# A change to a kernel

A Trainium2 kernel in Tile. Each change is traced through the code before it is run; then its result is given, and at the end why.

## The inputs

From the reference program:

~~~python
D_MODEL = 1024
BATCH = 1
SEQ = 512
DEPTH = 2
BLOCK = 128
HEAD_DIM = 64
N_BRANCH = 4
BRANCH_WIDTH = 512
EPS = 1e-6
A_HEADS = 8
IDX_HEADS = 8
IDX_DIM = 32
TOPK_MAX = 256
B_GROUPS = ((128, 1), (512, 4), (2048, 16))
B_HEADS = 8
C_HEADS = 8
C_NOPE = 64
C_ROPE = 32
C_V = 64
C_Q_LORA = 256
C_KV_LORA = 128
ROPE_THETA = 10000.0
D_HEADS = 8
D_KV_HEADS = 2
D_WINDOW = 128
NUM_BUCKETS = 32
MAX_DISTANCE = 2048
N_BIAS_HEADS = A_HEADS + len(B_GROUPS) * B_HEADS + D_HEADS
A_SIZES = (A_HEADS * HEAD_DIM, A_HEADS * HEAD_DIM, A_HEADS * HEAD_DIM, BRANCH_WIDTH,
           IDX_HEADS * IDX_DIM, IDX_DIM, IDX_HEADS)
B_SIZES = (len(B_GROUPS) * B_HEADS * HEAD_DIM,) * 3 + (BRANCH_WIDTH,)
C_SIZES = (C_Q_LORA, C_KV_LORA, C_ROPE, BRANCH_WIDTH)
D_SIZES = (D_HEADS * HEAD_DIM, D_KV_HEADS * HEAD_DIM, D_KV_HEADS * HEAD_DIM, BRANCH_WIDTH)
GATE_SIZES = (D_MODEL,) * N_BRANCH
IN_GROUPS = (A_SIZES, B_SIZES, C_SIZES, D_SIZES, GATE_SIZES)
def setup_inputs(seed: int = 0) -> dict:
    key = jax.random.key(seed)
    ks = jax.random.split(key, 16)
    f32 = jnp.float32
    def normal(k, shape, scale):
        return jax.random.normal(k, shape, f32) * scale
    def gain(k, shape):
        return 1.0 + 0.05 * jax.random.normal(k, shape, f32)
    return {
        'x': normal(ks[0], (BATCH, SEQ, D_MODEL), 1.0),
        'norm_gain': gain(ks[1], (DEPTH, D_MODEL)),
        'w_in': normal(ks[2], (DEPTH, D_MODEL, N_IN), D_MODEL ** -0.5),
        'qk_gain_a': gain(ks[3], (DEPTH, 2, HEAD_DIM)),
        'qk_gain_b': gain(ks[4], (DEPTH, 2, HEAD_DIM)),
        'qk_gain_c': gain(ks[5], (DEPTH, 2, C_NOPE + C_ROPE)),
        'qk_gain_d': gain(ks[6], (DEPTH, 2, HEAD_DIM)),
        'c_q_gain': gain(ks[7], (DEPTH, C_Q_LORA)),
        'c_kv_gain': gain(ks[8], (DEPTH, C_KV_LORA)),
        'w_q_b': normal(ks[9], (DEPTH, C_Q_LORA, C_HEADS * (C_NOPE + C_ROPE)), C_Q_LORA ** -0.5),
        'w_kv_b': normal(ks[10], (DEPTH, C_KV_LORA, C_HEADS * (C_NOPE + C_V)), C_KV_LORA ** -0.5),
        'sinks': normal(ks[11], (DEPTH, D_HEADS), 0.5),
        'rel_bias': normal(ks[12], (NUM_BUCKETS, N_BIAS_HEADS), 0.1),
        'w_branch': normal(ks[13], (DEPTH, N_BRANCH, BRANCH_WIDTH, D_MODEL), BRANCH_WIDTH ** -0.5),
        'w_out': normal(ks[14], (DEPTH, D_MODEL, D_MODEL), D_MODEL ** -0.5),
    }
def setup_inputs(seed=0):
    import zlib
    import numpy as np
    out = dict(_drawn_inputs(seed))
    spreads = {}
    factors = {'norm_gain': 2.729,
     'qk_gain_a': 8.0,
     'qk_gain_b': 8.0,
     'qk_gain_c': 8.0,
     'qk_gain_d': 8.0,
     'c_q_gain': 8.0,
     'c_kv_gain': 8.0,
     'sinks': 8.0,
     'rel_bias': 4.858}
    for name, (base, spread) in spreads.items():
        noise = np.random.default_rng([zlib.crc32(name.encode()), seed]).standard_normal(out[name].shape)
        drawn = base * np.exp(spread * noise) if base else spread * noise
        out[name] = jnp.asarray(drawn.astype(out[name].dtype))
    for name, factor in factors.items():
        out[name] = (out[name] * factor).astype(out[name].dtype)
    return out
~~~

## The kernel

This version passes the check below. Parts that the changes do not touch are left out, as marked.

~~~python
import math
from contextlib import ExitStack, nullcontext
import numpy as np
import concourse.bass as bass
import concourse.tile as tile
from concourse import mybir
F32 = mybir.dt.float32
F32R = mybir.dt.float32r
BF = mybir.dt.bfloat16
I32 = mybir.dt.int32
AF = mybir.ActivationFunctionType
OP = mybir.AluOpType
# ... lines 13 to 15 left out
D = 1024
S = 512
KT = D // 128
NT = S // 128
EPS = 1e-6
NEG = -1e30
BIG = 3e38
# ... lines 23 to 29 left out
OFF_G = OFF_D + 1280
Z_OFF = (OFF_A + 1536, OFF_B + 4608, OFF_C + 416, OFF_D + 768)
SEG_A = SEG_C = 0
SEG_D, SEG_G0, SEG_G1, SEG_G2 = 640, 1024, 1408, 1664
SEG_LEN = 1920
SEG_W = {SEG_A: 640, SEG_D: 384, SEG_G0: 384, SEG_G1: 256, SEG_G2: 256}
C_ROW = 40
PK = 160
R_CQ, R_CQS, R_CK, R_CKS = 27, 59, 91, 123
# ... lines 39 to 48 stand in the diff
         "ew": 24, "wd": 24, "wt": 24, "mn": 8, "tot": 8}
FIXED = {"w": 2048, "wr": 1024, "M": 2048, "xn": 8192, "rp": 8, **SMALL}
FIXED_F32 = ("wr", "M", *SMALL)
FIXED_F32R = ("w", "xn", "rp")
def chunk_cols(job):
    kind = job[0]
    r = np.arange
    if kind == "idx":
        return np.concatenate([OFF_A + 2048 + r(296), OFF_C + 384 + r(32)])
    if kind == "cin":
        return OFF_C + r(384)
    if kind == "pair":
        br, p = job[1], job[2]
        if br == BR_A:
# ... lines 63 to 73 left out
    kind = job[0]
    if kind in ("idx", "cin", "pair", "qk2", "d0", "d1"):
# ... lines 76 to 102 left out
def plan():
# ... lines 104 to 106 left out
        for _ in range(min(n, len(merges))):
            m = merges.pop(0)
            w.append(m)
    for i, br in enumerate(ORDER):
# ... lines 111 to 119 left out
        for p in range(4):
            if br == BR_B:
                for g in range(3):
# ... lines 123 to 126 left out
                    fill(next(n))
                w += [("mix", p)]
                continue
            if br == BR_D:
                w += [("z", br, p), ("attD", p)]
            elif br == BR_A:
                w += [("pair", br, p), ("z", br, p), ("attA", p)]
            else:
                if p % 2 == 0:
                    w += [("cq", p // 2)]
                w += [("ckv", p), ("z", br, p), ("attC", p)]
            fill(next(n))
            w += [("y", br, p)]
            if i < 3 and ORDER[i + 1] == BR_C and p == CIN_AT:
                w += [("cin",)]
        if i < 3:
            merges += [("merge", br, j) for j in range(8)]
# ... lines 144 to 153 left out
XLOAD = 2
MASK_POOL = 1
BOTH = (0, 1, 0, 0)
SQ_POOL = 7
NORM_AT = 7
PV64 = 1
D0_AT = 3
GAIN_POOL = 1
CLS_POOL = 0
# ... lines 163 to 168 stand in the diff
    table, off = [], 0
    for job in JOBS:
        for s in job_slots(job):
            n = sum(len(c) for _, _, c in s)
            table.append((job, s, off, n))
            off += n
    return table, off
SLOTS, WTOT = slot_table()
def t5_bucket(d):
    d = np.maximum(d, 0)
    logd = np.log(np.maximum(d, 1).astype(np.float32) / np.float32(16))
    large = 16 + (logd / np.float32(math.log(2048 / 16)) * np.float32(16)).astype(np.int32)
    return np.where(d < 16, d, np.minimum(large, 31))
def bias_onehot():
    oh = np.zeros((33, SEG_LEN), np.float32)
# ... lines 184 to 193 left out
    seg(SEG_G1, 256, 4 * (127 - u), 127 - u >= 0)
    seg(SEG_G2, 256, 4 * (127 - u), (127 - u >= 0) & ((127 - u) % 4 == 0))
    return oh
def rope_tables():
    half = 16
    freq = np.float32(10000.0) ** (-np.arange(half, dtype=np.float32) / np.float32(half))
    ang = np.arange(S, dtype=np.float32)[:, None] * freq[None, :].astype(np.float32)
    c, s = np.cos(ang).astype(np.float32), np.sin(ang).astype(np.float32)
    cos = np.concatenate([c, c], 1).reshape(NT, 128, 32).transpose(1, 0, 2)
# ... lines 203 to 209 stand in the diff
                sel[b + 2 * g + h, g, h * 64:(h + 1) * 64] = 1.0
    return sel
def build(ctx, tc, A, depth=2, dump=None):
    nc = tc.nc
    pe, ve, ac, gp, sy = nc.tensor, nc.vector, nc.scalar, nc.gpsimd, nc.sync
    cp = ctx.enter_context(tc.tile_pool(name="const", bufs=1))
    sp = ctx.enter_context(tc.tile_pool(name="sb", bufs=1))
    pp = ctx.enter_context(tc.tile_pool(name="ps", bufs=1, space=PSUM))
    dp = ctx.enter_context(tc.tile_pool(name="dr", bufs=1, space=DRAM))
# ... lines 219 to 226 left out
    def T(shape, dt, tag, pool=None):
        uid[0] += 1
        if tag in ring:
            slots = ring[tag]
            slots[0] += 1
            v = slots[1][(slots[0] - 1) % BUFS[tag]]
            if len(shape) == 2:
                return v
            names = "abcdefg"[:len(shape) - 1]
            return v.rearrange(f"p ({' '.join(names)}) -> p {' '.join(names)}",
                               **{x: m for x, m in zip(names[1:], shape[2:])})
        return (pool or sp).tile(shape, dt, name=f"{tag}_{uid[0]}", tag=tag, bufs=BUFS[tag])
    def ps_acc():
        return T([128, 512], F32, "acc", pp)
    def ps_s():
        return T([128, 512], F32, "S", pp)
    def ps_t(dt=F32):
        return T([128, 512], dt, "T", pp)
    def ps_o():
        return T([128, 512], F32, "T", pp)
    mm = pe.matmul
    def m_tiles():
        return [T([128, KT // 2, S], F32, "M") for _ in range(2)]
    cbuf = cp.tile([128, 3172 + fixed_size(FIXED_F32)], F32, name="cbuf")
    cbufr = cp.tile([128, 1152 + fixed_size(FIXED_F32R)], F32R, name="cbufr")
    fixed(cbuf, 3172, FIXED_F32)
    fixed(cbufr, 1152, FIXED_F32R)
    xt = m_tiles()
# ... lines 255 to 262 stand in the diff
    ve.memset(mhalf, -0.5)
    ac.activation(mhalf[:, :1], mhalf[:, :1], AF.Copy)
    gdram = dp.tile([C_ROW + 1, SEG_LEN], F32, name="gdram")
    def late_consts():
        with tc.issue_after(wdma[0].ins):
            sy.dma_start(idf, A["ident"])
# ... lines 269 to 275 stand in the diff
        sy.dma_start(rb, A["relb"])
        rhl = T([128, 1024], F32R, "qk")[:33, :2 * (C_ROW + 1)].rearrange("p (e c) -> p e c", e=2)
        ve.tensor_copy(rhl[:, 0], rb)
        ve.tensor_tensor(rhl[:, 1], rb, rhl[:, 0], op=OP.subtract)
        for i in range(4):
            oh = T([128, 512], F32, "tmp")[:33, :480]
            sy.dma_start(oh, A["onehot"][:, i * 480:(i + 1) * 480])
            ohr = T([128, 1024], F32R, "qk")[:33, :480]
            ac.copy(ohr, oh)
            o = ps_t()
            for e in range(2):
                mm(o[:C_ROW + 1, :480], rhl[:, e], ohr, start=e == 0, stop=e == 1)
            gs = T([128, 512], F32, "th")[:C_ROW + 1, :480]
            ve.tensor_copy(gs, o[:C_ROW + 1, :480])
            sy.dma_start(gdram[:, i * 480:(i + 1) * 480], gs)
    def load_bias(row, seg, n):
        b = T([128, 512], F32, "bias")[:, :n]
        g = gdram[row:row + 1, seg:seg + SEG_W[seg]]
        with tc.issue_after(wdma[0].ins):
# ... lines 295 to 297 left out
    def rsqrt(eng, r, ss, n, scale, eps=EPS):
        y = T([128, 8], F32, "nx")[:, :n]
        ins = eng.tensor_scalar(y, ss, scale, eps, op0=OP.mult, op1=OP.add)
        gp.tensor_tensor(r, y, mhalf[:, :n], op=OP.pow)
        return ins
    def layer(l, xt):
# ... lines 304 to 313 left out
        def next_slot(job, pin=lambda ins: ins):
# ... lines 315 to 317 left out
            raw = T([128, 1024], F32, "wr")[:, :n]
            wdma[0] = pin(sy.dma_start(raw, wbase[l, :, off:off + n]))
            hl = T([128, 2, 1024], F32R, "w")
            h, lo = hl[:, 0, :n], hl[:, 1, :n]
            pin(ac.copy(h, raw))
            lcnt[0] += LO_POOL.get(job[0], 0)
            e = ve
            if lcnt[0] >= 1:
                lcnt[0] -= 1
                e = gp
            pin(e.tensor_tensor(lo, raw, h, op=OP.subtract))
# ... lines 329 to 337 stand in the diff
                src = xt[kt // 4][:, kt % 4]
                g = pk[:, kt:kt + 1]
                pin(ac.activation(xg[kt][:, 0], src, AF.Copy, scale=g))
                last[1] = pin(ve.scalar_tensor_tensor(xg[kt][:, 1], src, g, xg[kt][:, 0], op0=OP.mult, op1=OP.subtract))
            def square(kt):
                src = xt[kt // 4][:, kt % 4]
                if kt == 0:
                    pin(ac.activation(sqa, src, AF.Square))
                else:
                    sq = T([128, 512], F32, "sq")
                    last[0] = pin(ac.activation(sq, src, AF.Square))
                    pin((gp if l == 0 and kt < SQ_POOL else ve).tensor_tensor(sqa, sqa, sq, op=OP.add))
            def load(k0, n):
                if l == 0:
                    pin(sy.dma_start(xt[k0 // 4][:, k0 % 4:k0 % 4 + n], A["xT"][:, k0:k0 + n]))
            load(0, 1)
            for i in range(4):
                if l == 0:
# ... lines 356 to 359 left out
                    slots.append(next_slot(("idx",), pin))
# ... lines 361 to 369 left out
            else:
                slots = [next_slot(("idx",)) for _ in range(4)]
            return xg, sqa, slots
        pin = tc.keep_in_program_order if l == 0 else lambda ins: ins
        last = [None, None]
        xg, sqa, idx_slots = gain_parts()
# ... lines 376 to 386 left out
        ve.tensor_tensor(rl, r2, rh, op=OP.subtract)
        dg = T([128, 2, 512], F32R, "dg")
# ... lines 389 to 407 left out
        def t_bank(slots, w, t, x=None):
            x = x or [xhl[:, :, kt] for kt in range(KT)]
            o = ps_acc()
            ts = slice(t * 128, (t + 1) * 128)
            for kt in range(KT):
                h, lo = slots[kt // 2]
                a = (kt % 2) * w
                xs = [x[kt][:, e, ts] for e in range(2)]
                mm(o[:, :w], xs[0], h[:, a:a + w], start=kt == 0, stop=False)
                mm(o[:, :w], xs[0], lo[:, a:a + w], start=False, stop=False)
                mm(o[:, :w], xs[1], h[:, a:a + w], start=False, stop=kt == KT - 1)
            return o
        def t_banks(slots, w, x):
            os = [ps_acc() for _ in range(NT)]
            for kt in range(KT):
                h, lo = slots[kt // 2]
                a = (kt % 2) * w
                for t, o in enumerate(os):
                    ts = slice(t * 128, (t + 1) * 128)
                    with tc.issue_after(norm_mm.ins) if kt >= NORM_AT else nullcontext():
                        mm(o[:, :w], x[kt][:, 0, ts], h[:, a:a + w], start=kt == 0, stop=False)
                        mm(o[:, :w], x[kt][:, 0, ts], lo[:, a:a + w], start=False, stop=False)
                        mm(o[:, :w], x[kt][:, 1, ts], h[:, a:a + w], start=False, stop=kt == KT - 1)
            return os
        def f_bank(parts, mh, ml, w=S):
            o = ps_acc()
            n = len(parts)
            for kt, (h, lo) in enumerate(parts):
                mm(o[:, :w], h, mh[kt], start=kt == 0, stop=False)
                mm(o[:, :w], h, ml[kt], start=False, stop=False)
                mm(o[:, :w], lo, mh[kt], start=False, stop=kt == n - 1)
            return o
        xhs = [xh[:, kt] for kt in range(KT)]
        xls = [xl[:, kt] for kt in range(KT)]
        def split_ps(hi, lo, src, scale=None):
            if scale is None:
                ac.copy(hi, src)
                ve.tensor_tensor(lo, src, hi, op=OP.subtract)
            else:
                ac.activation(hi, src, AF.Copy, scale=scale)
                ve.scalar_tensor_tensor(lo, src, scale, hi, op0=OP.mult, op1=OP.subtract)
        def u4():
# ... lines 450 to 457 stand in the diff
            env["d0"] = []
            for i in range(4):
                with ExitStack() as es:
                    if l == 0:
                        for j in last if i >= D0_AT else last[:2]:
                            es.enter_context(tc.issue_after(j.ins))
                    env["d0"].append(next_slot(("d0",)))
            for t in range(NT):
                o = evac(banks[t], 328, r2[:, t:t + 1])
                gp.tensor_copy(iw[:, t], o[:, 288:296])
                gp.tensor_copy(cpe[:, t], o[:, 296:328])
                kb = o[:, None, 256:288].to_broadcast([128, 2, 32])
                ac.copy(ikx[:, t, 0], kb)
                ve.tensor_tensor(ikx[:, t, 1], kb, ikx[:, t, 0], op=OP.subtract)
                if t == 0:
                    continue
                iqxx = T([128, 8, 2, 2, 32], F32R, "qk")
                for hh in range(2):
                    iqx = iqxx[:, 4 * hh:4 * hh + 4]
                    qb = o[:, hh * 128:hh * 128 + 128].rearrange("p (h d) -> p h d", h=4)
                    qb = qb[:, :, None, :].to_broadcast([128, 4, 2, 32])
                    ac.copy(iqx[:, :, :, 0, :], qb)
                    ve.tensor_tensor(iqx[:, :, :, 1, :], qb, iqx[:, :, :, 0, :], op=OP.subtract)
                    p = ps_t(F32R)
                    for h in range(4):
                        pe.transpose(p[:, h * 128:(h + 1) * 128], iqx[:, h], idr)
# ... lines 484 to 491 stand in the diff
            p = ps_t(F32R)
            for t in range(NT):
                pe.transpose(p[:, t * 128:(t + 1) * 128], ikx[:, t], idr)
            ac.copy(ikT, p)
            sc = [cbuf[:, a:a + n] for a, n in ((1440, 256), (1696, 384), (2080, 512))]
            for qb in range(1, NT):
                n = (qb + 1) * 128
                s0 = sc[qb - 1][:, :n]
                for h in range(8):
                    p = ps_s()
                    mm(p[:, :n], iqT[h][:, qb * 128:(qb + 1) * 128], ikT[:, :n], start=True, stop=True)
                    rl = T([128, 512], F32, "P")
                    ac.activation(rl[:, :n], p[:, :n], AF.Relu)
                    if h == 0:
                        ve.tensor_scalar(s0, rl[:, :n], iw[:, qb, 0:1], None, op0=OP.mult)
                    else:
                        ve.scalar_tensor_tensor(s0, rl[:, :n], iw[:, qb, h:h + 1], s0, op0=OP.mult, op1=OP.add)
                gp.affine_select(s0[:, n - 128:], s0[:, n - 128:], pattern=[[-1, 128]], compare_op=OP.is_ge, fill=NEG,
                                 base=0, channel_multiplier=1)
            return sc
        def topk_rounds(sc, notsel):
            for qb in range(1, NT):
                n = (qb + 1) * 128
                wk = sc[qb - 1][:, :n]
                for i in range(TOPK // 8):
                    mx = T([128, 8], F32, "mx")
                    ve.max(mx, wk)
                    ve.match_replace(wk, mx, wk, -BIG)
                    if i == TOPK // 8 - 1:
                        ve.tensor_scalar(notsel[qb - 1][:, :n], wk, -BIG, NEG, op0=OP.not_equal, op1=OP.mult)
                    yield
        def topk_after(ins, n=1):
            with tc.issue_after(ins.ins):
                for _ in range(n):
                    next(env["topk"], None)
        def evac(o, n, scale=1.0):
            raw = T([128, 512], F32, "raw")[:, :n]
# ... lines 529 to 533 left out
        def norm_heads(o, n, scale=1.0):
            o = evac(o, n * 64, scale)
            sq = T([128, 512], F32, "ssq")[:, :n * 64]
# ... lines 537 to 541 left out
            qn = T([128, 512], F32, "qh")[:, :n * 64].rearrange("p (h d) -> p h d", h=n)
            ins = ve.tensor_tensor(qn, o.rearrange("p (h d) -> p h d", h=n), r[:, :, None].to_broadcast([128, n, 64]),
                                   op=OP.mult)
            return qn, ins
        def heads_out(dst, qns, h0, gain=None, perm=False):
# ... lines 547 to 567 left out
        def do_pair(job):
            br = job[1]
# ... lines 570 to 574 left out
            for t in range(NT):
# ... lines 576 to 578 left out
                qn, last = norm_heads(o, 4)
# ... lines 580 to 586 left out
        def do_qk2(job):
            slots = [next_slot(job) for _ in range(4)]
            qns = []
            for t in range(NT):
                qn, last = norm_heads(t_bank(slots, 512, t), 8)
# ... lines 592 to 594 left out
        def do_dilated(job, qns):
# ... lines 596 to 610 left out
            pv = p.rearrange("p (t h d) -> p t h d", t=NT, h=2)
            split_ps(vv[:, :, :, 0:64], vv[:, :, :, 64:128], pv)
            return uq, ks, vv
        def do_d():
# ... lines 615 to 619 left out
            for t in range(NT):
                o = t_bank(slots, 384, t, x=xg)
                r = r2[:, t:t + 1]
                qn, last = norm_heads(o, 4, r)
# ... lines 624 to 636 left out
        def do_cin():
            slots = [next_slot(("cin",)) for _ in range(4)]
            cx = [T([128, 8 * 128], F32, "PT").rearrange("p (t d) -> p t d", t=NT), T([128, 1024], F32, "qk")[:, :NT * 128].rearrange("p (t d) -> p t d", t=NT)]
            for t in range(NT):
                o = evac(t_bank(slots, 384, t), 384)
                sq = T([128, 512], F32, "ssq")[:, :384]
# ... lines 643 to 652 left out
            cT = [[x[:, e] for x in cTt] for e in range(2)]
# ... lines 654 to 682 left out
        def do_cq(p, cT):
            h, lo = next_slot(("cq", p))
            qcs = []
            for t in range(NT):
# ... lines 687 to 689 left out
                ts = slice(t * 128, (t + 1) * 128)
# ... lines 691 to 697 left out
                sq = T([128, 512], F32, "ssq")[:, :384]
# ... lines 699 to 710 left out
        def do_cpair(p, cT, qcs):
# ... lines 712 to 714 left out
            for t in range(NT):
                if t % 2 == 0:
                    kc = T([128, 512], F32, "kc").rearrange("p (t h d) -> p t h d", t=2, h=2)[..., :96]
                ts = slice(t * 128, (t + 1) * 128)
                o = ps_acc()
                mm(o[:, :256], cT[0][2][:, ts], h[:, :256], start=True, stop=False)
                mm(o[:, :256], cT[0][2][:, ts], lo[:, :256], start=False, stop=False)
                mm(o[:, :256], cT[1][2][:, ts], h[:, :256], start=False, stop=True)
                split_ps(vv[:, t, :, 0:64], vv[:, t, :, 64:128], o[:, 128:256].rearrange("p (h d) -> p h d", h=2))
                o = evac(o, 128)
                sq = T([128, 512], F32, "ssq")[:, :128]
                ac.activation(sq, o, AF.Square)
                ss = T([128, 8], F32, "nss")[:, :2]
                ve.tensor_reduce(ss, sq.rearrange("p (h d) -> p h d", h=2), axis=AX.X, op=OP.add)
                gp.tensor_tensor(ss, ss, kpe[:, t, 32:33].to_broadcast([128, 2]), op=OP.add)
                r = T([128, 8], F32, "nr")[:, :2]
                rsqrt(gp, r, ss, 2, 1.0 / 96)
                ve.tensor_tensor(kc[:, t % 2, :, 0:64], o.rearrange("p (h d) -> p h d", h=2),
                                 r[:, :, None].to_broadcast([128, 2, 64]), op=OP.mult)
                gp.tensor_tensor(kc[:, t % 2, :, 64:96], kpe[:, t, None, 0:32].to_broadcast([128, 2, 32]),
                                 r[:, :, None].to_broadcast([128, 2, 32]), op=OP.mult)
                if t % 2 == 0:
                    continue
                hf = t // 2
                cs = slice(hf * 256, hf * 256 + 256)
                for u, x, i0, g in ((uq, qcs[hf], 2 * (p % 2), None), (uk, kc, 0, par[:96, 3:4])):
                    pt = ps_t()
                    for i in range(2):
                        for j in range(2):
                            pe.transpose(pt[:96, (2 * i + j) * 128:(2 * i + j + 1) * 128], x[:, j, i0 + i], idf)
                    for i in range(2):
                        split_ps(u[i][:96, 0, cs], u[i][:96, 1, cs], pt[:96, i * 256:(i + 1) * 256], g)
            return uq, uk, vv
        STEPS = {
            "full": [[(0, 0, 0, 1), (128, 1, 0, 2)], [(0, 2, 0, 3)], [(0, 3, 0, 4)]],
            "band": [[(0, 0, 0, 1), (128, 1, 0, 2)], [(0, 2, 1, 2), (256, 3, 2, 2)]],
            "class": [[(0, 0, 0, 1), (128, 1, 1, 1), (256, 2, 2, 1), (384, 3, 3, 1)]],
        }
        def scores(kind, step, qk, bias, nm, den, mask, sink, both):
            s = ps_s()
            o = 0
# ... lines 756 to 773 stand in the diff
                sa, sb = src[qb]
                if kind == "full":
                    bs = bias[:, 512 - n:512]
                    if mask is not None and qb > 0:
                        bm = T([128, 512], F32, "bm")[:, :n]
                        (gp if MASK_POOL else ve).tensor_tensor(bm, bs, mask(qb, n), op=OP.add)
                        bs = bm
                else:
                    bs = bias[:, 256 - n:256]
                if sb is not None:
                    bm = T([128, 512], F32, "bm")[:, :n]
                    ve.tensor_tensor(bm, sb, bs, op=OP.add)
                    bs = bm
                ve.tensor_tensor_reduce(p[:, off:off + n], sa, bs, op0=OP.add, op1=OP.min,
                                        scale=-1.0, scalar=BIG if sink is None else sink[1],
                                        accum_out=nm[:, qb:qb + 1])
                ac.activation(p[:, off:off + n], p[:, off:off + n], AF.Exp, bias=nm[:, qb:qb + 1], scale=-1.0,
                              accum_out=den[:, qb:qb + 1])
            return p
        def norm_p(step, p, nm, den, sink):
            q0, q1 = step[0][1], step[-1][1] + 1
            if sink is not None:
                es = T([128, 4], F32, "es")
                ac.activation(es[:, q0:q1], nm[:, q0:q1], AF.Exp, bias=sink[0], scale=1.0)
                ve.tensor_tensor(den[:, q0:q1], den[:, q0:q1], es[:, q0:q1], op=OP.add)
            rd = T([128, 4], F32, "rd")
            ve.reciprocal(rd[:, q0:q1], den[:, q0:q1])
# ... lines 801 to 848 stand in the diff
                            q0 = (2 * hf + e) * 128
                            n = (2 - e) * 128
                            ops = [(0, 128, ph), (0, 128, pl)]
# ... lines 852 to 879 stand in the diff
                return ac.copy(nat_view(dst[a:a + 64], perm), perm_view(o[:64], perm))
            tmp = T([128, 512], F32, "tmp")
            ac.copy(tmp[a:a + 64], o[b:b + 64])
            return ve.tensor_tensor(dst[a:a + 64], o[a:a + 64], tmp[a:a + 64], op=OP.add)
        def do_z(n, p):
            h, lo = next_slot(("z", n, p))
            o = f_bank([(h[:, k * 128:(k + 1) * 128], lo[:, k * 128:(k + 1) * 128]) for k in range(KT)], xhs, xls)
            th = T([128, 512], F32, "th")
            ac.activation(th, o, AF.Tanh, scale=0.5)
            sz = T([128, 512], F32, "sz")
            ve.scalar_tensor_tensor(sz, th, 1.0, o, op0=OP.add, op1=OP.mult)
            return sz
        def y_out(y):
            yy = T([128, 2, 512], F32R, "y")
            ac.copy(yy[:, 0], y)
# ... lines 895 to 897 left out
        def do_merge(n, ft, ys):
            slots = [next_slot(("merge", n, ft)) for _ in range(2)]
# ... lines 900 to 903 left out
            th = T([128, 512], F32, "th")
            ac.activation(th, g, AF.Tanh, scale=0.5)
            o = f_bank([part(8 + j) for j in range(4)], [y[0] for y in ys], [y[1] for y in ys])
            if ft // 4 not in merged:
                merged[ft // 4] = T([128, KT // 2, S], F32, "M")
            m = merged[ft // 4][:, ft % 4]
            if ft not in started:
                started.add(ft)
                ve.scalar_tensor_tensor(m, th, 1.0, o, op0=OP.add, op1=OP.mult)
            else:
                tm = T([128, 512], F32, "tmp")
                ve.scalar_tensor_tensor(tm, th, 1.0, o, op0=OP.add, op1=OP.mult)
                ve.tensor_tensor(m, m, tm, op=OP.add)
        def head_stack(uq, ks, h, hk=None):
            k = ks[h if hk is None else hk]
            def f(qb, k0, n):
                q = uq[:, h, qb * 128:(qb + 1) * 128]
                return [(q, k[:, e, k0:k0 + n]) for e in range(2)]
            def both(qb):
                return [(uq[:, h, qb * 128:(qb + 1) * 128], k[:, :, qb * 128:(qb + 1) * 128])]
# ... lines 924 to 934 stand in the diff
            nm, den = nat[:, :, :, 0, :], nat[:, :, :, 1, :]
            mn = T([128, NT, 2], F32, "mn")
            ve.tensor_tensor(mn, nm[:, 0], nm[:, 1], op=OP.min)
            ve.tensor_tensor(mn, mn, nm[:, 2], op=OP.min)
            ew = T([128, 3, NT, 2], F32, "ew")
            for g in range(3):
                ve.tensor_tensor(ew[:, g], mn, nm[:, g], op=OP.subtract)
            ac.activation(ew, ew, AF.Exp)
            wd = T([128, 3, NT, 2], F32, "wd")
            for g in range(3):
                ve.tensor_tensor(wd[:, g], ew[:, g], den[:, g], op=OP.mult)
            tot = T([128, NT, 2], F32, "tot")
            ve.tensor_tensor(tot, wd[:, 0], wd[:, 1], op=OP.add)
            ve.tensor_tensor(tot, tot, wd[:, 2], op=OP.add)
# ... lines 949 to 952 left out
            pt = ps_s()
            for t in range(NT):
                pe.transpose(pt[:6, t * 128:(t + 1) * 128], wt[:, t].rearrange("p g h -> p (g h)"), idf)
            ac.copy(wrow[0:6], pt[:6])
            ve.tensor_tensor(wrow[32:38], pt[:6], wrow[0:6], op=OP.subtract)
            s = T([128, 512], F32, "s")
            for g in range(3):
                o = ps_s()
                mm(o, sel[:, g], wrow, start=True, stop=True)
                if g == 0:
                    ve.tensor_tensor(s, o, sg[0], op=OP.mult)
                else:
                    ve.tensor_tensor(sg[g], o, sg[g], op=OP.mult)
                    ve.tensor_tensor(s, s, sg[g], op=OP.add)
            return s
        ys = [[None] * 4 for _ in range(4)]
# ... lines 969 to 971 left out
        for w in PLAN:
# ... lines 973 to 990 left out
            elif kind == "attB":
                p, g = w[1:]
                uq, ks, vv = env["pair"]
                if g == 0:
                    stt_ = T([128, 3, NT, 2, 2], F32, "st")
                    nat = T([128, 3, NT, 2, 2], F32, "nat")
                    env["nat", p], env["sg", p] = nat, [T([128, 512], F32, "G") for _ in range(3)]
                dst = stt_ if g else nat
# ... lines 999 to 1002 left out
                if g:
                    sd = T([128, 16], F32, "sd", dp)
                    sy.dma_start(sd, stt_[:, g].rearrange("p t a h -> p (t a h)"))
                    sv = sd.rearrange("p (t e) -> (p t) e", e=4).rearrange("(t j) e -> j t e", j=128)
# ... lines 1007 to 1012 left out
            elif kind == "cin":
                cT = do_cin()
# ... lines 1015 to 1018 left out
            elif kind == "attC":
# ... lines 1020 to 1022 left out
                def qk_c(h):
                    def f(qb, k0, n):
                        q = [uq[h][:96, e, qb * 128:(qb + 1) * 128] for e in range(2)]
                        k = [uk[h][:96, e, k0:k0 + n] for e in range(2)]
                        return [(q[0], k[0]), (q[0], k[1]), (q[1], k[0])]
                    def both(qb):
                        ts = slice(qb * 128, (qb + 1) * 128)
                        return [(uq[h][:96, 0, ts], uk[h][:96, :, ts]), (uq[h][:96, 1, ts], uk[h][:96, 0, ts])]
# ... lines 1031 to 1035 left out
            elif kind == "attA":
# ... lines 1037 to 1039 left out
                att_pair(BR_A, "full", p, lambda h: head_stack(uq, ks, h), lambda h: lambda kb: vv[:, kb, h],
                         lambda h: load_bias(2 * p + h, SEG_A, 512), True, False, s, st("nm"), st("den"),
                         mask=lambda h: lambda qb, n: notsel[qb - 1][:, :n])
# ... lines 1043 to 1045 left out
            elif kind == "attD":
# ... lines 1047 to 1049 left out
                last = att_pair(BR_D, "band", p, lambda h: head_stack(uqs[p], ks, h, p // 2), lambda h: lambda kb: vv[:, kb, p // 2],
                         lambda h: load_bias(32 + 2 * p + h, SEG_D, 256), True, False, s, st("nm"), st("den"),
                         sink=lambda h: (pk[:, 19 + 2 * p + h:20 + 2 * p + h], nsink[:, 2 * p + h:2 * p + h + 1]))
# ... lines 1053 to 1069 left out
            elif kind == "out":
                ft = w[1]
                h, lo = next_slot(w)
                xr = T([128, 512], F32, "xr")
# ... lines 1074 to 1078 left out
                xn = T([128, 512], F32, "tmp") if xnew is None else xnew[ft // 4][:, ft % 4]
# ... lines 1080 to 1083 left out
    for l in range(1, depth):
        xsrc.append(dp.tile([128, KT, S], F32, name=f"x{l}"))
    for l in range(depth):
        xt = layer(l, xt)
def host_arrays(inp, depth=2):
# ... lines 1089 to 1092 left out
    for l in range(depth):
        src = {"w_in": g["w_in"][l], "w_q_b": g["w_q_b"][l], "w_kv_b": g["w_kv_b"][l], "w_out": g["w_out"][l]}
# ... lines 1095 to 1106 left out
        for i, nm in enumerate(("qk_gain_a", "qk_gain_b", "qk_gain_d")):
# ... lines 1108 to 1139 left out
~~~

## The check

Each version is built for the chip and then run in the instruction-level simulator with its race detector on. The run must end, and the outputs must be finite and agree with the reference within bounds. A version can fail by a data race, a semaphore race, a deadlock, NaN or inf, wrong values, a read of memory that it has not written, or a refusal by the build. The simulator fills memory that was never written with NaN and refuses most reads of bytes that still belong to an earlier tile. Tile gives a tile its slot at its first write; tiles of one tag take their slots in the order in which the code first writes them, while other ready work may be reordered; a deadlock over slots is found when the kernel is built. The race detector takes semaphore waits and drains, with what follows from them, as order. Queue order serves between TensorE's matmuls and transposes, except in the row-tile case below; on another engine it does not order a compute instruction's write after an earlier compute instruction's read, whatever the distance. It also counts as data races, when nothing orders them, two engines on one PSUM bank and 32-partition quadrant, reads included; two matmuls from different row tiles of one tiling mode into one bank and quadrant; and two Pool instructions in which different Q7 cores both read or both write the same 16 partitions, the cores being counted from each operand's start partition. A wait on an engine's compute instruction covers its earlier compute instructions. Most reads of SBUF or PSUM bytes last written under another tensor's name are refused, padding included.

## Change 1, to the kernel above

~~~diff
--- before.py
+++ after.py
@@ -39,10 +39,10 @@
 BR_A, BR_B, BR_C, BR_D = range(4)
 BUFS = {
     "acc": 4, "S": 3, "T": 5,
-    "M": 2, "xn": 1, "U4": 8, "y": 4, "G": 6, "cT": 4, "wr": 3, "w": 6, "PT": 2, "P": 5, "bias": 3,
-    "s": 3, "tmp": 2, "th": 3, "sz": 3, "ssq": 2, "qn": 2, "qh": 6, "qk": 3, "nx": 6, "nss": 3, "nr": 5,
-    "ikT": 1, "iq": 1, "raw": 4, "sq": 2, "dg": 1, "rp": 2, "xr": 3, "mx": 4,
-    "nm": 5, "den": 5, "es": 2, "rd": 3, "st": 1, "nat": 3, "sd": 4,
+    "M": 2, "xn": 1, "U4": 8, "y": 4, "G": 6, "cT": 4, "wr": 2, "w": 5, "PT": 4, "P": 6, "bias": 3,
+    "s": 3, "tmp": 2, "th": 3, "sz": 3, "ssq": 2, "qn": 2, "qh": 6, "qk": 3, "nx": 8, "nss": 4, "nr": 8,
+    "ikT": 1, "iq": 2, "raw": 5, "sq": 2, "dg": 1, "rp": 2, "xr": 3, "mx": 4,
+    "nm": 8, "den": 8, "es": 4, "rd": 6, "st": 1, "nat": 3, "sd": 4,
     "cq": 2, "kc": 2, "bm": 5, "mn": 2, "ew": 2, "wd": 2, "tot": 2, "wt": 2,
 }
 SMALL = {"nx": 8, "nss": 8, "nr": 8, "mx": 8, "nm": 4, "den": 4, "es": 4, "rd": 4, "st": 48, "nat": 48,
@@ -163,6 +163,7 @@
 TOPK_D = 0
 TOPK_ATTD = 0
 TOPK_B = (1, 1, 1, 1)
+AHEAD = 3
 PLAN = plan()
 JOBS = [w for w in PLAN if w[0] in ("idx", "pair", "qk2", "v", "z", "merge", "out", "cin", "cq", "ckv", "d0", "d1")]
 def slot_table():
@@ -203,7 +204,7 @@
     sin = np.concatenate([-s, s], 1).reshape(NT, 128, 32).transpose(1, 0, 2)
     return np.ascontiguousarray(np.stack([cos, sin], 1))
 def selectors():
-    sel = np.zeros((38, 3, 128), np.float32)
+    sel = np.zeros((128, 3, 128), np.float32)
     for b in (0, 32):
         for g in range(3):
             for h in range(2):
@@ -255,8 +256,8 @@
     idf, ones, mhalf = cbuf[:, 0:128], cbuf[:, 128:256], cbuf[:, 256:264]
     rope = cbuf[:, 264:520].rearrange("p (i t d) -> p i t d", i=2, t=NT)
     onesr = cbufr[:, 1024:1152]
-    idr, wrow = cbufr[:, 0:128], cbufr[:38, 128:640]
-    sel = cbufr[:38, 640:1024].rearrange("p (g c) -> p g c", g=3)
+    idr, wrow = cbufr[:, 0:128], cbufr[:, 128:640]
+    sel = cbufr[:, 640:1024].rearrange("p (g c) -> p g c", g=3)
     ve.memset(ones, 1.0)
     ve.tensor_copy(onesr, ones)
     ve.memset(wrow.bitcast(F32), 0.0)
@@ -269,7 +270,7 @@
         ve.tensor_copy(idr, idf)
     def later_consts():
         sy.dma_start(rope, A["rope"])
-        sf = T([128, 512], F32, "ssq")[:, :384][:38].rearrange("p (g c) -> p g c", g=3)
+        sf = T([128, 512], F32, "ssq")[:, :384].rearrange("p (g c) -> p g c", g=3)
         sy.dma_start(sf, A["sel"])
         ve.tensor_copy(sel, sf)
         rb = T([128, 512], F32, "qn")[:, :256][:33, :C_ROW + 1]
@@ -329,9 +330,7 @@
             return h, lo
         def gain_parts():
             xg = [T([128, 2, 512], F32R, "y") for _ in range(4)]
-            for i in range(2):
-                b = T([128, 2, 1024], F32R, "PT")
-                xg += [b[:, :, j * 512:(j + 1) * 512] for j in range(2)]
+            xg += [T([128, 2, 512], F32R, "PT") for _ in range(4)]
             sqa = T([128, 512], F32, "s")
             slots = []
             def parts(kt):
@@ -450,8 +449,8 @@
             return T([128, 2, 512], F32R, "U4")
         env = {}
         def do_idx():
-            iqx_ = T([128, KT // 2, S], F32R, "iq")
-            iqT = [T([128, 512], F32R, "G") for _ in range(4)] + [iqx_[:, h] for h in range(4)]
+            iqx_ = [T([128, 2, S], F32R, "iq") for _ in range(2)]
+            iqT = [T([128, 512], F32R, "G") for _ in range(4)] + [iqx_[h // 2][:, h % 2] for h in range(4)]
             ikT = T([128, 512], F32R, "ikT")
             ikx = T([128, 2 * NT, 2, 2, 32], F32R, "qk")[:, :NT]
             banks = t_banks(idx_slots, 328, xg)
@@ -484,8 +483,8 @@
                     ts = slice(t * 128, (t + 1) * 128)
                     pv = p.rearrange("p (h q) -> p h q", h=4)
                     if hh:
-                        ac.copy(iqx_[:, 0:2, ts], pv[:, 0:2])
-                        ve.tensor_copy(iqx_[:, 2:4, ts], pv[:, 2:4])
+                        ac.copy(iqx_[0][:, :, ts], pv[:, 0:2])
+                        ve.tensor_copy(iqx_[1][:, :, ts], pv[:, 2:4])
                     else:
                         for h in range(4):
                             (ac.copy if h < 2 else ve.tensor_copy)(iqT[h][:, ts], pv[:, h])
@@ -756,18 +755,14 @@
             src = {}
             for off, qb, k0, nk in step:
                 n = nk * 128
-                if nk == 1 and both:
-                    ops = qk.both(qb)
-                    for i, (a, b) in enumerate(ops):
-                        mm(s[:, o:o + (256 if i == 0 else 128)], a, b, start=i == 0, stop=i == len(ops) - 1)
-                    src[qb] = s[:, o:o + 128], s[:, o + 128:o + 256]
-                    o += 256
-                else:
-                    ops = qk(qb, k0 * 128, n)
-                    for i, (a, b) in enumerate(ops):
-                        mm(s[:, o:o + n], a, b, start=i == 0, stop=i == len(ops) - 1)
-                    src[qb] = s[:, o:o + n], None
-                    o += n
+                one = nk == 1 and both
+                ops = qk.both(qb) if one else qk(qb, k0 * 128, n)
+                for i, (a, b) in enumerate(ops):
+                    w = n if not one else 256 if i == 0 else 128
+                    yield
+                    env["mm"] = mm(s[:, o:o + w], a, b, start=i == 0, stop=i == len(ops) - 1)
+                src[qb] = (s[:, o:o + 128], s[:, o + 128:o + 256]) if one else (s[:, o:o + n], None)
+                o += 256 if one else n
             p = T([128, 512], F32, "P")
             for off, qb, k0, nk in step:
                 n = nk * 128
@@ -801,48 +796,70 @@
             for off, qb, k0, nk in step:
                 gp.tensor_scalar(p[:, off:off + nk * 128], p[:, off:off + nk * 128], rd[:, qb:qb + 1], 0.0,
                                  op0=OP.mult, op1=OP.add)
-        def attend(kind, qk, v, bias, nm, den, norm, both, mask=None, sink=None):
-            o = ph = pl = None
-            for step in STEPS[kind]:
-                if kind == "class":
-                    p = T([128, 512], F32, "P")
-                    for i in range(2):
-                        s = ps_s()
-                        for j in range(2):
-                            mm(s[:, j * 256:(j + 1) * 256], *qk.both(2 * i + j)[0], start=True, stop=True)
-                        sv = s.rearrange("p (j e k) -> p j e k", j=2, e=2)
-                        sb = T([128, 512], F32, "bm")[:, :256].rearrange("p (j k) -> p j k", j=2)
-                        (gp if CLS_POOL else ve).tensor_tensor(sb, sv[:, :, 1], bias[:, None, 0:128].to_broadcast([128, 2, 128]),
-                                         op=OP.add)
-                        for j in range(2):
-                            qb = 2 * i + j
-                            pv = p[:, qb * 128:(qb + 1) * 128]
-                            ve.tensor_tensor_reduce(pv, sv[:, j, 0], sb[:, j], op0=OP.add, op1=OP.min, scale=-1.0,
-                                                    scalar=BIG, accum_out=nm[:, qb:qb + 1])
-                            ac.activation(pv, pv, AF.Exp, bias=nm[:, qb:qb + 1], scale=-1.0,
-                                          accum_out=den[:, qb:qb + 1])
+        def class_scores(qk, bias, nm, den):
+            p = T([128, 512], F32, "P")
+            for i in range(2):
+                s = ps_s()
+                for j in range(2):
+                    yield
+                    env["mm"] = mm(s[:, j * 256:(j + 1) * 256], *qk.both(2 * i + j)[0], start=True, stop=True)
+                sv = s.rearrange("p (j e k) -> p j e k", j=2, e=2)
+                sb = T([128, 512], F32, "bm")[:, :256].rearrange("p (j k) -> p j k", j=2)
+                (gp if CLS_POOL else ve).tensor_tensor(sb, sv[:, :, 1], bias[:, None, 0:128].to_broadcast([128, 2, 128]),
+                                                       op=OP.add)
+                for j in range(2):
+                    qb = 2 * i + j
+                    pv = p[:, qb * 128:(qb + 1) * 128]
+                    ve.tensor_tensor_reduce(pv, sv[:, j, 0], sb[:, j], op0=OP.add, op1=OP.min, scale=-1.0,
+                                            scalar=BIG, accum_out=nm[:, qb:qb + 1])
+                    ac.activation(pv, pv, AF.Exp, bias=nm[:, qb:qb + 1], scale=-1.0,
+                                  accum_out=den[:, qb:qb + 1])
+            return p
+        class Head:
+            def __init__(self, kind, qk, v, bias, nm, den, norm, both, mask=None, sink=None):
+                self.kind, self.qk, self.v, self.bias, self.nm, self.den = kind, qk, v, bias, nm, den
+                self.norm, self.both, self.mask, self.sink = norm, both, mask, sink
+                self.o = self.ph = self.pl = None
+                self.p = {}
+            def scores(self, step):
+                if self.kind == "class":
+                    p = yield from class_scores(self.qk, self.bias, self.nm, self.den)
                 else:
-                    p = scores(kind, step, qk, bias, nm, den, mask, sink, both)
-                if norm:
-                    norm_p(step, p, nm, den, sink)
+                    p = yield from scores(self.kind, step, self.qk, self.bias, self.nm, self.den, self.mask, self.sink,
+                                          self.both)
+                if self.norm:
+                    norm_p(step, p, self.nm, self.den, self.sink)
+                self.p[step[0]] = p
+            def turn(self, step, between):
+                kind, p = self.kind, self.p.pop(step[0])
                 if kind != "full" and step is STEPS[kind][0] or kind == "full" and step[-1][1] in (1, 2):
                     nb = {"band": 8, "class": 4, "full": 4 * step[-1][1]}[kind]
-                    phl = T([128, 2, nb * 128], F32R, "PT")
-                    ph, pl = phl[:, 0], phl[:, 1]
+                    self.ph, self.pl = [T([128, nb * 128], F32R, "PT") for _ in range(2)]
                 pt = ps_t()
                 blocks = [(qb, k0 + j) for off, qb, k0, nk in step for j in range(nk)]
+                behind = None
                 for i in range(len(blocks)):
-                    pe.transpose(pt[:, i * 128:(i + 1) * 128], p[:, i * 128:(i + 1) * 128], idf)
+                    with tc.issue_after(behind.ins) if behind is not None else nullcontext():
+                        t = pe.transpose(pt[:, i * 128:(i + 1) * 128], p[:, i * 128:(i + 1) * 128], idf)
+                    if i < len(blocks) - 1:
+                        behind = between(t)
                 if kind == "full":
                     i = 0
                     for off, qb, k0, nk in step:
                         src = pt[:, i * 128:(i + nk) * 128].rearrange("p (k q) -> p k q", k=nk)
-                        hh = ph.rearrange("p (k e q) -> p k e q", e=2, q=128)[:, :nk, qb % 2]
-                        ll = pl.rearrange("p (k e q) -> p k e q", e=2, q=128)[:, :nk, qb % 2]
+                        hh = self.ph.rearrange("p (k e q) -> p k e q", e=2, q=128)[:, :nk, qb % 2]
+                        ll = self.pl.rearrange("p (k e q) -> p k e q", e=2, q=128)[:, :nk, qb % 2]
                         split_ps(hh, ll, src)
                         i += nk
+                else:
+                    b0 = 0 if step[0][1] == 0 else 3
+                    n = len(blocks) * 128
+                    split_ps(self.ph[:, b0 * 128:b0 * 128 + n], self.pl[:, b0 * 128:b0 * 128 + n], pt[:, :n])
+            def values(self, step):
+                kind, v, ph, pl = self.kind, self.v, self.ph, self.pl
+                if kind == "full":
                     if step[-1][1] % 2:
-                        o = o or ps_o()
+                        o = self.o = self.o or ps_o()
                         hf = step[-1][1] // 2
                         for kb in range(2 * hf + 2):
                             e = int(kb == 2 * hf + 1)
@@ -852,28 +869,28 @@
                             if e and PV64:
                                 ops = [(0, 64, ph), (0, 64, pl), (64, 128, ph)]
                             for i, (a, b, x) in enumerate(ops):
-                                mm(o[:b - a, q0:q0 + n], v(kb)[:, a:b], x[:, (2 * kb + e) * 128:(2 * kb + 2) * 128],
-                                   start=kb == 0 and i == 0, stop=bool(e) and i == len(ops) - 1, skip_group_check=True)
-                else:
-                    b0 = 0 if step[0][1] == 0 else 3
-                    n = len(blocks) * 128
-                    split_ps(ph[:, b0 * 128:b0 * 128 + n], pl[:, b0 * 128:b0 * 128 + n], pt[:, :n])
-            if kind != "full":
-                o = ps_o()
-                for kb in range(NT):
-                    if kind == "class":
-                        c = slice(kb * 128, kb * 128 + 128)
-                        for i, (a, x) in enumerate(((0, ph), (0, pl), (64, ph))):
-                            mm(o[:64, c], v(kb)[:, a:a + 64], x[:, c], start=i == 0, stop=i == 2)
-                        continue
-                    b0, n = 2 * kb, (2 if kb < 3 else 1) * 128
-                    ops = [(0, 128, ph), (0, 128, pl)]
-                    if kb == 3 and PV64:
-                        ops = [(0, 64, ph), (0, 64, pl), (64, 128, ph)]
-                    for i, (a, b, x) in enumerate(ops):
-                        mm(o[:b - a, kb * 128:kb * 128 + n], v(kb)[:, a:b], x[:, b0 * 128:b0 * 128 + n],
-                           start=kb == 0 and i == 0, stop=kb == NT - 1 and i == len(ops) - 1, skip_group_check=True)
-            return o
+                                yield
+                                env["mm"] = mm(o[:b - a, q0:q0 + n], v(kb)[:, a:b], x[:, (2 * kb + e) * 128:(2 * kb + 2) * 128],
+                                               start=kb == 0 and i == 0, stop=bool(e) and i == len(ops) - 1,
+                                               skip_group_check=True)
+                elif step is STEPS[kind][-1]:
+                    o = self.o = ps_o()
+                    for kb in range(NT):
+                        if kind == "class":
+                            c = slice(kb * 128, kb * 128 + 128)
+                            for i, (a, x) in enumerate(((0, ph), (0, pl), (64, ph))):
+                                yield
+                                env["mm"] = mm(o[:64, c], v(kb)[:, a:a + 64], x[:, c], start=i == 0, stop=i == 2)
+                            continue
+                        b0, n = 2 * kb, (2 if kb < 3 else 1) * 128
+                        ops = [(0, 128, ph), (0, 128, pl)]
+                        if kb == 3 and PV64:
+                            ops = [(0, 64, ph), (0, 64, pl), (64, 128, ph)]
+                        for i, (a, b, x) in enumerate(ops):
+                            yield
+                            env["mm"] = mm(o[:b - a, kb * 128:kb * 128 + n], v(kb)[:, a:b], x[:, b0 * 128:b0 * 128 + n],
+                                           start=kb == 0 and i == 0, stop=kb == NT - 1 and i == len(ops) - 1,
+                                           skip_group_check=True)
         def o_sum(dst, o, h, perm):
             a, b = (0, 64) if h == 0 else (64, 0)
             if perm:
@@ -924,11 +941,46 @@
             f.both = both
             return f
         def att_pair(br, kind, p, qk, v, bias, norm, perm, dst, nm, den, **kw):
-            for h in range(2):
-                extra = {k: f(h) for k, f in kw.items()}
-                o = attend(kind, qk(h), v(h), bias(h), nm(h), den(h), norm, BOTH[br], **extra)
-                last = o_sum(dst, o, h, perm)
-            return last
+            heads = {}
+            units = [(h, step) for h in range(2) for step in STEPS[kind]]
+            last = [None]
+            def scores_of(i):
+                h, step = units[i]
+                if h not in heads:
+                    heads[h] = Head(kind, qk(h), v(h), bias(h), nm(h), den(h), norm, BOTH[br],
+                                    **{k: f(h) for k, f in kw.items()})
+                yield from heads[h].scores(step)
+            def values_of(i):
+                h, step = units[i]
+                yield from heads[h].values(step)
+                if step is STEPS[kind][-1]:
+                    last[0] = o_sum(dst, heads[h].o, h, perm)
+            def step_on(work):
+                while work:
+                    env["mm"] = None
+                    try:
+                        next(work[0])
+                    except StopIteration:
+                        work.pop(0)
+                    if env["mm"] is not None:
+                        return env["mm"]
+            work = []
+            for i in range(min(AHEAD, len(units))):
+                for _ in scores_of(i):
+                    pass
+            for i, (h, step) in enumerate(units):
+                if i + AHEAD < len(units):
+                    work.append(scores_of(i + AHEAD))
+                def between(t):
+                    with tc.issue_after(t.ins):
+                        return step_on(work)
+                heads[h].turn(step, between)
+                while work:
+                    step_on(work)
+                work.append(values_of(i))
+            while work:
+                step_on(work)
+            return last[0]
         def st(tag):
             return lambda h: T([128, NT], F32, tag)
         def mix(p, nat, sg):
~~~

### Trace

1. The diff, hunk by hunk:
   - `BUFS`: `wr` 3→2, `w` 6→5, `PT` 2→4, `P` 5→6, `iq` 1→2, `raw` 4→5, and more slots for `nx`, `nss`, `nr`, `nm`, `den`, `es`, `rd`.
   - `AHEAD = 3` is added.
   - `selectors`, `wrow`, `sel` and `sf` go from 38 to 128 partitions.
   - `gain_parts`: four `PT` tiles of [128,2,512] replace two of [128,2,1024].
   - `do_idx`: two `iq` tiles of [128,2,512] replace one of [128,4,512].
   - `scores`: becomes a generator that yields before each matmul into its `S` bank. `class_scores` is split out the same way.
   - `attend`: becomes class `Head` with `scores`, `turn`, `values`. `ph` and `pl` become separate `PT` tiles held on the object.
   - `att_pair`: scores run three units ahead, and queued matmuls are placed between transposes with `tc.issue_after`.

2. Space. `PT` was 2 × 8192 = 16384 bytes per partition and is now 4 × 4096 = 16384. `iq` was 8192 and is 2 × 4096. `P` and `raw` add 2048 each. `w` gives back 8192 (2048 elements of 4 bytes) and `wr` gives back 4096. The small tags add a few hundred bytes. The printed net is a decrease, so no space refusal comes from these lines.

3. 128-row selectors. The product `mm(o, sel[:, g], wrow, ...)` now contracts over 128 partitions. Who writes rows 38..127? `ve.memset(wrow.bitcast(F32), 0.0)` now covers all 128 rows of `wrow`. `sel` is written in full by `ve.tensor_copy(sel, sf)`, with `sf` loaded from `A["sel"]`, whose host table is zero outside rows `b + 2*g + h`. Zero times zero adds nothing, and the writes `wrow[0:6]` and `wrow[32:38]` start at quadrants as before. This closes.

4. `w` and `wr` rings. `T` returns fixed slots in turn, so a live slot would be overwritten if more than five `w` slots were taken before the first is used. The index job takes four, and `t_banks(idx_slots, ...)` is traced before the four `d0` slots are taken. `do_qk2` and `do_cin` take four, `do_merge` two. Each `wr` slot is read by the copy and the subtraction traced right after its DMA. The start of `do_d` is left out, so its exact use of `d0` cannot be traced; nothing printed needs a sixth slot.

5. `gain_parts` and `do_idx`. `xg` has four `y` and four `PT` tiles, eight in all, indexed `[kt][:, 0]` and `[:, 1]`. `iqT[4+h]` is `iqx_[h // 2][:, h % 2]`: h = 0,1 in tile 0 and h = 2,3 in tile 1. The copies `pv[:, 0:2]` and `pv[:, 2:4]` go to those same tiles. Correct.

6. `S` and `P` slots in the pipeline. Before the loop, units 0, 1, 2 have their scores traced: three `P` tiles alive. During turn 0 unit 3's scores are made: four alive, against six slots. Each `S` tile is read by the reductions traced right after its matmuls, so a later `S` write waits only on earlier work. The `issue_after` edges run t0 → mm → t1 → mm, all forward in trace order. No cycle shows here.

7. PSUM groups. Interleaving puts a score matmul in an `S` bank between transposes into a `T` bank and value matmuls into another `T` bank. Two live tiles never share a bank, so one group's `start` does not clear another's bits; the Trainium skill's PSUM page limits that clearing to the written bank and its quadrants. This closes.

8. The new `ph`/`pl` state. `turn` writes `self.ph, self.pl = [T(...) for _ in range(2)]` under its condition, and `values` reads `kind, v, ph, pl = self.kind, self.v, self.ph, self.pl`. When does that read execute? `values` is a generator, so its body starts at its first `next`, not at `work.append(values_of(i))`.

9. Trips for `"band"`. Its units are h0s0, h0s1, h1s0, h1s1. A new pair is made only where `step is STEPS[kind][0]`. `values` for h0s0 begins during turn h0s1, does nothing since the step is not the last, and ends. `values` for h0s1 begins during turn h1s0, on head 0's object, whose fields head 1 does not touch. Correct. `"class"` has one step per head, so each `values` reads its own object too, with the last run by the final `while work`.

10. Trips for `"full"`, used by `attA`. The last query blocks of the steps are 1, 2, 3. A new pair is made where `step[-1][1] in (1, 2)`, that is at s0 (`nb` = 4) and s1 (`nb` = 8).
    - i = 0 (h0s0): `turn` creates pair X of 512 columns, transposes blocks (0,0), (1,0), (1,1), and `split_ps` fills X. `scores_of(3)` is drained. Then `work.append(values_of(0))`, not started.
    - i = 1 (h0s1): `scores_of(4)` is appended behind it. `turn` runs its allocation first, as `step[-1][1]` = 2, and sets `self.ph, self.pl` to pair Y of 1024 columns. The first transpose follows, then `between(t)`, as 0 < 3 − 1. `step_on` calls `next(work[0])`, which is `values_of(0)`.
    - `values` for h0s0 now starts and takes `self.ph`, which is Y.

11. Does that generator read anything for s0? `step[-1][1] % 2` is 1, so yes: `hf` = 0, `kb` runs over 0 and 1. The first matmul has `x` = `ph`, columns 0:256 of Y. The first write of Y is in `split_ps(hh, ll, src)` of turn h0s1, traced after its three transposes and their two `between` calls. So the first matmul placed there reads Y with no earlier write. Pair X, holding the needed probabilities, is never read.

12. Could anything start `values_of(0)` before the reassignment? After turn 0, `while work: step_on(work)` precedes the append, and the next statement that steps `work` is inside turn 1. Nothing in between advances it. The old code ran the value matmuls within the same step's iteration, so its local `ph` was still X. The suspicion stands, and is independent of schedule.

13. Remaining trips. i = 2 (h0s2) makes no pair, and its `values`, started in turn h1s0, reads head 0's Y, which by then has blocks of qb 2 and 3. That is right. i = 4 (h1s1) repeats the fault of i = 1. If stale data were accepted, query blocks 0 and 1 would be wrong as well. Other consumers of `heads`, such as `last[0]`, are set by `o_sum` after the last step and are fine.

14. Weighing. The rings, the selectors, the banks and the slot counts close on printed lines. The late binding of `self.ph` is certain in every `"full"` pair: value matmuls of step 0 read the `PT` tiles of step 1 before any write. Since a tile gets its slot at its first write, a build-time complaint or slot deadlock is a smaller possibility. Wrong values would be the later symptom if the read were let through. The forecast is failure as a read of a tile never written.

Verdict before the run: it reads memory that it has not written, or goes out of bounds (chance of passing: 3 in 100).

### Result

The version read memory that it had not written, or went out of bounds.

~~~text
RuntimeError: Attempt to read data for sbuf tensor PT_522_2050 (id: 238) accessed memory that's potentially conflicting with
  - PT_411_1696 (line 239, 
~~~

## Trying a fix

Steps 10 and 11 found this. PT_522_2050 is the tile being read, likely step 0's late-bound pair Y, not yet written; PT_411_1696, at line 239, is the other tile on those bytes. The message is cut after that line number. `values` needs the pair bound in its own `turn`.

~~~diff
--- before.py
+++ after.py
@@ -821,5 +821,5 @@
                 self.norm, self.both, self.mask, self.sink = norm, both, mask, sink
                 self.o = self.ph = self.pl = None
-                self.p = {}
+                self.p, self.hl = {}, {}
             def scores(self, step):
                 if self.kind == "class":
@@ -837,4 +837,5 @@
                     self.ph, self.pl = [T([128, nb * 128], F32R, "PT") for _ in range(2)]
                 pt = ps_t()
+                self.hl[step[0]] = self.ph, self.pl
                 blocks = [(qb, k0 + j) for off, qb, k0, nk in step for j in range(nk)]
                 behind = None
@@ -857,5 +858,6 @@
                     split_ps(self.ph[:, b0 * 128:b0 * 128 + n], self.pl[:, b0 * 128:b0 * 128 + n], pt[:, :n])
             def values(self, step):
-                kind, v, ph, pl = self.kind, self.v, self.ph, self.pl
+                kind, v = self.kind, self.v
+                ph, pl = self.hl.pop(step[0])
                 if kind == "full":
                     if step[-1][1] % 2:
~~~

Each step's `turn` records its pair before any later step can replace it, so `values` for step 0 reads X, which `split_ps` has filled. Steps 1 and 2 still share Y. X and Y take the four `PT` slots, and the next head's pair waits for X's value matmuls, already traced. No bytes are added. The remaining risk is a second fault in the interleaving or in left-out lines, hidden by the early stop. Chance of passing: 84 in 100.

The patched version passed the check.

The pass confirms that `self.hl` gives each step's `values` the pair that its own `turn` used; the simulator showed it, and the patched version was not run on a chip. The patch cures the fault, in both heads of a `"full"` pair. It gives up no overlap: `AHEAD`, the queue and the `tc.issue_after` placement stay.

## Why change 1 failed

The deciding rule is Python's, and it comes from the code: a generator's body runs from its first `next`, so an object field read there has the value of that moment, not of the append. The check adds its refusal of bytes last written under another tensor's name.

Before change 1, `ph` was a local of `attend`, and the value matmuls for query blocks 0 and 1 of a `"full"` head ran in the same step as the `split_ps` that filled it, before step 1 made a new pair. A chip would be harmed (not run): the code multiplies the wrong pair for query blocks 0 and 1, whatever bytes it holds.

The trace in hindsight. The forecast was right. Steps 10 and 11 decided it, after step 8 asked when the generator body runs. The result settles step 14's doubt between a build-time complaint and a refused read: the read was refused. The pass of the patched version supports steps 3, 5, 6 and 7 in the simulator, as the ahead-running scores, the bank use and the 128-row selectors stand there unchanged. Step 4 rested partly on the left-out start of `do_d`, and the same pass settles it for `w` at 5 and `wr` at 2.

To carry over. When straight-line kernel code is turned into queued generators, check for each object field read inside the generator whether it is reassigned between the append and the moment the read runs, at the first `next` or at a later one, above all a field that holds a newly made tile.
